# A change to a kernel

A Trainium2 kernel in Tile. Each change is traced through the code before it is run; then its result is given, and at the end why.

## The inputs

From the reference program:

~~~python
D_MODEL = 1024
BATCH = 1
SEQ = 1024
DEPTH = 1
CHUNK = 64
Q_BLOCK = 128
NORM_EPS = 1e-6
MLA_HEADS = 8
MLA_Q_RANK = 384
MLA_KV_RANK = 256
MLA_NOPE = 64
MLA_ROPE = 32
MLA_QK_DIM = MLA_NOPE + MLA_ROPE
MLA_V = 64
ROPE_THETA = 10000.0
FOX_HEADS = 8
FOX_HEAD_DIM = 64
FOX_WIDTH = FOX_HEADS * FOX_HEAD_DIM
SSM_HEADS = 16
SSM_HEAD_DIM = 64
SSM_INNER = SSM_HEADS * SSM_HEAD_DIM
SSM_GROUPS = 2
SSM_STATE = 128
SSM_CONV = 4
SSM_XBC = SSM_INNER + 2 * SSM_GROUPS * SSM_STATE
D_FF = 2816
FFN_CONV = 3
N_BRANCH = 3
MLA_OUT = MLA_HEADS * MLA_V
MLA_IN = MLA_Q_RANK + MLA_KV_RANK + MLA_ROPE
FOX_IN = 3 * FOX_WIDTH + FOX_HEADS
SSM_IN = SSM_INNER + SSM_XBC + SSM_HEADS
GATE_IN = N_BRANCH * D_MODEL
D_IN = MLA_IN + FOX_IN + SSM_IN + GATE_IN
kernel_name = "hybrid_mla_fox_ssd_gated_block"
~~~

The reference program's inputs, by name, type and shape:

~~~text
x: float32 [1, 1024, 1024]
positions: int32 [1, 1024]
norm_mix_g: float32 [1, 1024]
w_in: float32 [1, 1024, 7864]
b_gate: float32 [1, 3072]
mla_q_norm_g: float32 [1, 384]
mla_w_uq: float32 [1, 384, 768]
mla_kv_norm_g: float32 [1, 256]
mla_w_ukv: float32 [1, 256, 1024]
mla_q_gain: float32 [1, 96]
mla_k_gain: float32 [1, 96]
fox_q_gain: float32 [1, 64]
fox_k_gain: float32 [1, 64]
fox_b_f: float32 [1, 8]
ssm_conv_w: float32 [1, 4, 1536]
ssm_conv_b: float32 [1, 1536]
ssm_dt_bias: float32 [1, 16]
ssm_A_log: float32 [1, 16]
ssm_D: float32 [1, 16]
ssm_norm_g: float32 [1, 1024]
w_br_mla: float32 [1, 512, 1024]
w_br_fox: float32 [1, 512, 1024]
w_br_ssm: float32 [1, 1024, 1024]
w_out: float32 [1, 1024, 1024]
norm_ffn_g: float32 [1, 1024]
ffn_w_up: float32 [1, 1024, 5632]
ffn_conv_w: float32 [1, 3, 5632]
ffn_conv_b: float32 [1, 5632]
ffn_w_down: float32 [1, 2816, 1024]
~~~

## The kernel

This version passes the check below. Parts that the changes do not touch are left out, as marked.

~~~python
import math
from contextlib import ExitStack
import numpy as np
import concourse.bass as bass
import concourse.tile as tile
from concourse import mybir
from concourse.masks import make_identity
from concourse._compat import with_exitstack
F32 = mybir.dt.float32
F32R = mybir.dt.float32r
BF16 = mybir.dt.bfloat16
I32 = mybir.dt.int32
AF = mybir.ActivationFunctionType
ALU = mybir.AluOpType
AX = mybir.AxisListType.X
PSUM = bass.MemoryType.PSUM
DRAM = bass.MemoryType.DRAM
P = 128
D = 1024
S = 1024
NT = S // P
NK = D // P
EPS = 1e-6
MAGIC = 12582912.0
RSQRT_MAGIC = 0x5F3759DF
NEG = -1.0e30
C_Q, C_KV, C_FQ, C_F, C_Z, C_XBC, C_DT, C_G = 0, 384, 672, 2208, 2216, 3240, 4776, 4792
FF = 2816
NFF = FF // P
NFH = NFF // 2
def f32(ap):
    return ap.bitcast(F32)
@with_exitstack
def block_kernel(ctx: ExitStack, tc: tile.TileContext, x, positions, norm_mix_g, w_in, b_gate,
# ... lines 35 to 39 left out
    V, A, G, T, SY = nc.vector, nc.scalar, nc.gpsimd, nc.tensor, nc.sync
    def TP(name, bufs, **kw):
        if kw.get("space") != DRAM:
            kw["reuse_waits"] = "tile"
        return tc.tile_pool(name=name, bufs=bufs, **kw)
    cp = ctx.enter_context(TP("const", 1))
    phn = ctx.enter_context(ExitStack())
    hp = phn.enter_context(TP("hn", 1))
# ... lines 48 to 51 left out
    def const(shape, dt, name):
        return (cp if name in keep else cp2).tile(shape, dt, name=name, tag=name)
    def scratch(shape, name, dt=F32):
        return dp.tile(shape, dt, name=name, tag=name)
# ... lines 56 to 69 left out
    cp.tile([P, 8], F32, name="lead", tag="lead")
    rp0 = ctx.enter_context(TP("lead_r", 1, side="right"))
    rp0.tile([P, 24], F32, name="leadr", tag="leadr")
    ident = const([P, P], F32, "ident")
    make_identity(nc, ident)
    cp2.tile([P, 8], F32, name="lead2", tag="lead2")
    identb = const([P, P], BF16, "identb")
    G.tensor_copy(identb, ident)
    ones = const([P, P], F32, "ones")
    G.memset(ones, 1.0)
    tri = const([P, P], F32, "tri")
    G.affine_select(out=tri, in_=ones, compare_op=ALU.is_ge, fill=0.0, base=0,
                    pattern=[[1, P]], channel_multiplier=-1)
    strict = const([P, P], F32, "strict")
    G.affine_select(out=strict, in_=ones, compare_op=ALU.is_gt, fill=0.0, base=0,
                    pattern=[[-1, P]], channel_multiplier=1)
    mssd = const([P, 4, P], BF16, "mssd")
    G.memset(mssd, 0.0)
    G.affine_select(out=mssd, in_=mssd, compare_op=ALU.is_ge, fill=NEG, base=0,
                    pattern=[[0, 4], [1, P]], channel_multiplier=-1)
    mfox = const([P, P], BF16, "mfox")
    G.memset(mfox, 0.0)
    G.affine_select(out=mfox, in_=mfox, compare_op=ALU.is_ge, fill=NEG, base=0,
                    pattern=[[-1, P]], channel_multiplier=1)
    mmla = const([P, P], BF16, "mmla")
    G.memset(mmla, 0.0)
    G.memset(mmla[0:64, 64:128], NEG)
    def bcast(src, n, name, pool=None):
        t = (pool or cp2).tile([P, n], F32, name=name, tag=name, bufs=1)
        SY.dma_start(t, src.partition_broadcast(P))
        return t
    pc_g = const([P, 84], F32, "pc_g")
    pc_f1 = const([P, 88], F32, "pc_f1")
    pc_f2 = const([P, 88], F32, "pc_f2")
    pc_n = const([P, NK], F32, "pc_n")
    gq_col = const([96, 1], F32, "gq_col")
    gk_col = const([96, 1], F32, "gk_col")
    fq_col = const([P, 1], F32, "fq_col")
    fk_col = const([P, 1], F32, "fk_col")
    cnt = [0]
    def uid(s):
        cnt[0] += 1
        return f"{s}_{cnt[0]}"
    def split(h, l, src, he=None, le=None):
        he = he or A
        le = le or V
        i = A.activation(h, src, AF.Copy) if he is A else he.tensor_copy(h, src)
        return i, le.tensor_sub(l, src, f32(h))
    def rsqrt(pool, y, v, n):
        yi = pool.tile([P, n], I32, name=uid("rs_i"), tag="rs_i")
        V.tensor_single_scalar(yi, v.bitcast(I32), 1, op=ALU.logical_shift_right)
        V.tensor_scalar(y.bitcast(I32), yi, -1, RSQRT_MAGIC, op0=ALU.mult, op1=ALU.add)
        vh = pool.tile([P, n], F32, name=uid("rs_v"), tag="rs_v")
        V.tensor_scalar_mul(vh, v, -0.5)
        for _ in range(3):
            t = pool.tile([P, n], F32, name=uid("rs_t"), tag="rs_t")
# ... lines 126 to 131 left out
    def mm3(ps, lh, ll, rh, rl, nk):
        n = 3 * nk
        i = 0
        for k in range(nk):
            for a, b in ((lh, rh), (lh, rl), (ll, rh)):
                T.matmul(ps, a(k), b(k), start=(i == 0), stop=(i == n - 1))
                i += 1
    def alloc_hn():
        h = [hp.tile([P, NK, 512], F32R, name=uid("hnh"), tag=f"hnh{i}") for i in range(2)]
        l = [hp.tile([P, NK, 512], F32R, name=uid("hnl"), tag=f"hnl{i}") for i in range(2)]
        return h, l
    def norm_tile(pool, tag, spool, psp, xt, gbc, h, l, t, ptag):
        wide = t > 1
        if wide:
            xg = pool.tile([P, D], F32, name=uid("xg"), tag="xg", bufs=1)
            G.tensor_mul(xg, xt, gbc)
        xn = pool.tile([P, D], F32, name=uid("xn"), tag=tag)
        ss = spool.tile([P, 1], F32, name=uid("nss"), tag="nss")
        A.activation(xn, xt, AF.Square, accum_out=ss)
        v = spool.tile([P, 1], F32, name=uid("nv"), tag="nv")
        V.tensor_scalar(v, ss, 1.0 / D, EPS, op0=ALU.mult, op1=ALU.add)
        r = spool.tile([P, 1], F32, name=uid("nr"), tag="nr")
        rsqrt(spool, r, v, 1)
        if wide:
            A.activation(xn, xg, AF.Copy, scale=r)
        else:
            V.scalar_tensor_tensor(out=xn, in0=xt, scalar=r, in1=gbc, op0=ALU.mult, op1=ALU.mult)
        half, c0 = t // 4, (t % 4) * P
        for g in range(2):
            pt = psp.tile([P, 4, P], F32, name=uid("pt"), tag=ptag, bufs=2)
# ... lines 162 to 169 left out
    def tok(hl, t):
        half, c0 = t // 4, (t % 4) * P
        return lambda k: hl[half][:, k, c0:c0 + P]
    w_inv = w_in[0].rearrange("(k p) c -> p k c", p=P)
    small = const([P, NT, 24], F32, "small")
    pjp = ExitStack()
    psp = pjp.enter_context(TP("psb", 1, space=PSUM))
    def acc(name="acc", tag="mm"):
        return psp.tile([P, 512], F32, name=uid(name), tag=tag, bufs=4 if tag == "mm" else 2)
    def tps(shape=None):
        return psp.tile(shape or [P, 4, P], F32, name=uid("tp"), tag="tp", bufs=2)
    def rotary(rp):
        def rt():
            return rp.tile([P, NT, 16], F32, name=uid("rt"), tag="rt", bufs=8)
        def rts(a, m, b):
            o = rt()
            G.tensor_scalar(o, a, float(m), float(b), op0=ALU.mult, op1=ALU.add)
            return o
        def radd(a, b):
            o = rt()
            G.tensor_add(o, a, b)
            return o
        def rround(a, m):
            return rts(rts(a, m, MAGIC), 1.0, -MAGIC)
        pos_i = rp.tile([P, NT], I32, name="pos_i", tag="pos_i", bufs=1)
        SY.dma_start(pos_i, positions.rearrange("o (t p) -> p (o t)", p=P))
        pos_f = rp.tile([P, NT], F32, name="pos_f", tag="pos_f", bufs=1)
        tc.keep_in_program_order(G.tensor_copy(pos_f, pos_i))
        invt = rp.tile([P, 16], F32, name="invt", tag="invt", bufs=1)
# ... lines 199 to 201 left out
        ang = rt()
        G.tensor_mul(ang, pos_f.unsqueeze(2).to_broadcast([P, NT, 16]),
                     invt.unsqueeze(1).to_broadcast([P, NT, 16]))
        TWO_PI = 2.0 * math.pi
        def parts(c):
            p1 = round(c * 2.0 ** 8) / 2.0 ** 8
            p2 = round((c - p1) * 2.0 ** 19) / 2.0 ** 19
            return p1, p2, c - p1 - p2
        CP = parts(TWO_PI)
        def reduced(n, c):
            k = rround(n, c / TWO_PI)
            r = None
            for pc, p2 in zip(parts(c), CP):
                d = radd(rts(n, pc, 0.0), rts(k, -p2, 0.0))
                r = d if r is None else radd(r, d)
            return r
# ... lines 218 to 231 left out
        rc = rt()
        V.tensor_scalar(rc, r, lim, -lim, op0=ALU.min, op1=ALU.max)
        ra = rt()
        V.scalar_tensor_tensor(out=ra, in0=rc, scalar=-1.0, in1=rc, op0=ALU.mult, op1=ALU.max)
        hpi = rp.tile([P, 1], F32, name="hpi", tag="hpi", bufs=1)
        G.memset(hpi, math.pi / 2)
        A.activation(sin, rc, AF.Sin)
        A.activation(cos, ra, AF.Sin, bias=hpi, scale=-1.0)
    def columns(rp):
        pr = rp.tile([84, P], F32, name="pr_g", tag="pr", bufs=1)
# ... lines 242 to 244 left out
        pt = psp.tile([P, 84], F32, name="pcp", tag="tp", bufs=2)
        T.transpose(pt, pr, ident[0:84, 0:84])
        A.activation(pc_g, pt, AF.Copy, scale=0.5)
        for dst, srcs in ((pc_f1, (ffn_conv_w[:, 0, :], ffn_conv_w[:, 1, :])),
                          (pc_f2, (ffn_conv_w[:, 2, :], ffn_conv_b))):
            pr = rp.tile([88, P], F32, name=uid("pr_f"), tag="pr", bufs=1)
            for i, s in enumerate(srcs):
                SY.dma_start(pr[44 * i:44 * i + 44, :], s.rearrange("o (r p) -> (o r) p", p=P))
            pt = psp.tile([P, 88], F32, name=uid("pcp"), tag="tp", bufs=2)
            T.transpose(pt, pr, ident[0:88, 0:88])
            A.activation(dst, pt, AF.Copy)
        pr = rp.tile([NK, P], F32, name="pr_n", tag="prn", bufs=1)
        SY.dma_start(pr, ssm_norm_g.rearrange("o (r p) -> (o r) p", p=P))
        pt = psp.tile([P, NK], F32, name="pcn", tag="tp", bufs=2)
# ... lines 259 to 272 left out
    cos = chp.tile([P, NT, 16], F32, name="cos", tag="cos")
    sin = chp.tile([P, NT, 16], F32, name="sin", tag="sin")
    ssk = chp.tile([P, P], F32, name="ssk", tag="ssk")[:, 0:NT]
    krs = chp.tile([P, NT, 32], F32, name="krs", tag="krs")
    def four(n):
        return chp.tile([P, 4, 5, P], F32R, name=uid(n), tag=n)
# ... lines 279 to 282 left out
    with ExitStack() as p0:
# ... lines 284 to 288 left out
        def wsplit(pool, tag, shape, pieces):
            h = pool.tile(shape, F32R, name=tag + "h", tag=tag + "h", bufs=1)
            l = pool.tile(shape, F32R, name=tag + "l", tag=tag + "l", bufs=1)
            for k, c0, c1, srcs in pieces:
                raw = mp.tile([P, 1, 512], F32, name=uid("raw"), tag="raw", bufs=3)[:, 0, :]
                for a, b, src in srcs:
                    SY.dma_start(raw[:, a:b], src)
                split(h[:, k, c0:c1], l[:, k, c0:c1], raw[:, 0:c1 - c0])
            return h, l
        def load_x(t):
            xt = ap_.tile([P, D], F32, name=uid("xt"), tag="xt", bufs=3)
            SY.dma_start(xt, x[0, t * P:(t + 1) * P, :])
            xts.append(xt)
        w1h, w1l = (mp.tile([P, NK, 384], F32R, name=n, tag=n, bufs=1) for n in ("w1h", "w1l"))
        w2h, w2l = (mp.tile([P, NK, 312], F32R, name=n, tag=n, bufs=1) for n in ("w2h", "w2l"))
        def load_cols(k0, k1, c0=0, c1=672):
            if k1 <= 6:
                raw = wraw[k0 // 3][:, k0 % 3:k0 % 3 + k1 - k0, :]
            elif k1 == 7:
                raw = mp.tile([P, 1, 672], F32, name=uid("raw"), tag="sq", bufs=1)
            else:
                raw = mp.tile([P, 1, 512], F32, name=uid("raw"), tag="raw", bufs=3)[:, :, 0:c1 - c0]
            SY.dma_start(raw, w_inv[:, k0:k1, C_Q + c0:C_Q + c1])
            return k0, k1, c0, c1, raw
        def split_cols(k0, k1, c0, c1, raw):
            if c0 == 0:
                split(w1h[:, k0:k1, :], w1l[:, k0:k1, :], raw[:, :, 0:384])
            if c1 == 672:
                split(w2h[:, k0:k1, 0:288], w2l[:, k0:k1, 0:288], raw[:, :, 384 - c0:672 - c0])
# ... lines 318 to 322 left out
        rfd = mp.tile([P, NK, 24], F32, name="rfd", tag="rfd", bufs=1)
# ... lines 324 to 333 left out
        for t in range(NT):
# ... lines 335 to 347 left out
            sq = mp.tile([P, 672], F32, name=uid("sq"), tag="sq", bufs=1)
            ss = mp.tile([P, 2], F32, name=uid("ss"), tag="ss")
# ... lines 350 to 354 left out
            v = mp.tile([P, 2], F32, name=uid("v2"), tag="v2")
            V.tensor_scalar(v[:, 0:1], ss[:, 0:1], 1.0 / 384, EPS, op0=ALU.mult, op1=ALU.add)
            V.tensor_scalar(v[:, 1:2], ss[:, 1:2], 1.0 / 256, EPS, op0=ALU.mult, op1=ALU.add)
            r = mp.tile([P, 2], F32, name=uid("r2"), tag="r2")
            rsqrt(mp, r, v, 2)
            cn = mp.tile([P, 640], F32, name=uid("cn"), tag="cn", bufs=1)
# ... lines 361 to 379 left out
    def f32r_halves(w):
        return w.rearrange("p a b c -> p (a b c)")[:, 0:NK * 256].rearrange("p (k c) -> p k c", c=256)
    def load_v(h, l, c0):
        for k in range(0, NK, 2):
            raw = fvp.tile([P, 2, 256], F32, name=uid("raw"), tag="vr", bufs=2)
            SY.dma_start(raw, w_inv[:, k:k + 2, C_FQ + 1024 + c0:C_FQ + 1280 + c0])
            split(h[:, k:k + 2, :], l[:, k:k + 2, :], raw)
        return h, l
    def values(t, c0, vt):
        vh, vl = vcols[c0 // 256]
        p = acc("fxv", "mv")[:, 0:256]
        mm3(p, tok(hnh, t), tok(hnl, t), lambda k: vh[:, k, :], lambda k: vl[:, k, :], NK)
        split(vt[:, :, 0:64], vt[:, :, 64:128], p.rearrange("p (h d) -> p h d", d=64))
        SY.dma_start(fv_d[t * P:(t + 1) * P, c0 // 64:c0 // 64 + 4, :], f32(vt))
    raws = []
    def load512(c0):
        for k in range(0, NK, 2):
            if c0 == C_Z:
                raw = zrp.tile([P, 2, 512], F32, name=uid("raw"), tag="zr", bufs=4)
            else:
                raw = f32(fpl.tile([P, 2, 512], F32R, name=uid("raw"), tag=("wh", "wl")[k // 2 % 2]))
            SY.dma_start(raw, w_inv[:, k:k + 2, c0:c0 + 512])
            raws.append((k, raw))
    def heads_turn(t, qn, kn):
        for src, col, dsts in ((qn, gq_col, (q_h, q_l)), (kn, gk_col, (k_h, k_l))):
            for g in range(2):
# ... lines 406 to 408 left out
                sh = mp.tile([96, 4, P], F32R, name=uid("sh"), tag="sh")
                sl = mp.tile([96, 4, P], F32R, name=uid("sl"), tag="sl")
# ... lines 411 to 415 left out
    with ExitStack() as pm:
# ... lines 417 to 421 left out
        def rope(eng, dst, src, t, n):
            c = cos[:, t:t + 1, :].to_broadcast([P, n, 16])
            s = sin[:, t:t + 1, :].to_broadcast([P, n, 16])
            a, b = src[:, :, 0:16], src[:, :, 16:32]
            for op, o, u, w in ((eng.tensor_sub, dst[:, :, 0:16], c, s), (eng.tensor_add, dst[:, :, 16:32], s, c)):
                t1, t2 = (mp.tile([P, n, 16], F32, name=uid("rp"), tag=f"rp{i}_{n}", bufs=1) for i in (1, 2))
                eng.tensor_mul(t1, a, u)
                eng.tensor_mul(t2, b, w)
                op(o, t1, t2)
        vcols = [load_v(*(fvp.tile([P, NK, 256], F32R, name=n, tag=n) for n in ("vh", "vl")), 0)]
        for t in range(NT):
            if t == 5:
                vcols.append(load_v(*(f32r_halves(four(n)) for n in ("chA", "clA")), 256))
            qn = mp.tile([P, 8, 96], F32, name=uid("qn"), tag="qn")
            kv = mp.tile([P, 8, 64], F32, name=uid("kv"), tag="kv")
            vv = mp.tile([P, 8, P], F32R, name=uid("vv"), tag="vv", bufs=1)
# ... lines 438 to 453 left out
            sq = mp.tile([P, 8, 96], F32, name=uid("sq"), tag="sq", bufs=1)
            A.activation(sq, qn, AF.Square)
            ssq = mp.tile([P, 16], F32, name=uid("ssq"), tag="ssq")
            V.reduce_sum(ssq[:, 0:8], sq, axis=AX)
            kn = mp.tile([P, 8, 96], F32, name=uid("kn"), tag="kn")
# ... lines 459 to 461 left out
            vq = mp.tile([P, 16], F32, name=uid("vq"), tag="vq")
            V.tensor_scalar(vq, ssq, 1.0 / 96, EPS, op0=ALU.mult, op1=ALU.add)
            rq = mp.tile([P, 16], F32, name=uid("rq"), tag="rq")
# ... lines 465 to 467 left out
            qr = mp.tile([P, 8, 32], F32, name=uid("qr"), tag="qr", bufs=1)
            G.tensor_mul(qr, qn[:, :, 64:96], grq.unsqueeze(1).to_broadcast([P, 8, 32]))
            rope(G, qn[:, :, 64:96], qr, t, 8)
            krg = mp.tile([P, 1, 32], F32, name=uid("krg"), tag="krg", bufs=1)
            G.tensor_mul(krg, krs[:, t:t + 1, :], grk.unsqueeze(1))
            krr = mp.tile([P, 1, 32], F32, name=uid("krr"), tag="krr", bufs=1)
# ... lines 474 to 477 left out
        for i in range(NT + 3):
            values(i % NT, i // NT * 256, fvp.tile([P, 4, P], F32R, name=uid("fv"), tag="fv", bufs=2))
# ... lines 480 to 482 left out
        for t in range(3, NT):
            values(t, 256, zrp.tile([P, 4, P], F32R, name=uid("fv"), tag="fv", bufs=4))
# ... lines 485 to 487 left out
    def set512(n):
        return [xp.tile([P, NK, 512], F32R, name=uid(i), tag=f"{i}{n % 2}", bufs=1) for i in ("w5h", "w5l")]
    w5 = [set512(n) for n in (1, 0)][::-1]
    sets = [0]
    def split512():
        k, raw = raws.pop(0)
        if k == 0:
            sets[0] += 1
            if sets[0] > 2:
                w5.append(set512(sets[0] - 1))
        h, l = w5[sets[0] - 1]
        split(h[:, k:k + 2, :], l[:, k:k + 2, :], raw)
# ... lines 500 to 510 left out
    b24 = fp.tile([P, 24], F32, name="b24", tag="b24")
    SY.dma_start(b24[:, 0:8], fox_b_f[0].partition_broadcast(P))
    SY.dma_start(b24[:, 8:24], ssm_dt_bias[0].partition_broadcast(P))
    def ft(n, shape=(P, NT, 24), d=F32):
        return fp.tile(list(shape), d, name=n, tag=n)
# ... lines 516 to 518 left out
    def gate_sums():
        V.tensor_add(yv, small, b24.unsqueeze(1).to_broadcast([P, NT, 24]))
        V.scalar_tensor_tensor(out=yn, in0=yv, scalar=-1.0, in1=yv, op0=ALU.mult, op1=ALU.min)
# ... lines 522 to 531 left out
        V.scalar_tensor_tensor(out=q_, in0=q_, scalar=1.0, in1=s_, op0=ALU.add, op1=ALU.mult)
        V.tensor_scalar_max(mn[:, :, 8:24], yv[:, :, 8:24], 0.0)
        V.scalar_tensor_tensor(out=dt, in0=q_[:, :, 8:24], scalar=2.0, in1=mn[:, :, 8:24],
                               op0=ALU.mult, op1=ALU.add)
        V.tensor_scalar_min(mn[:, :, 0:8], yv[:, :, 0:8], 0.0)
        V.scalar_tensor_tensor(out=lf, in0=q_[:, :, 0:8], scalar=-2.0, in1=mn[:, :, 0:8],
                               op0=ALU.mult, op1=ALU.add)
# ... lines 539 to 543 left out
        V.scalar_tensor_tensor(out=dtA, in0=dt, scalar=-1.0,
                               in1=Ab.unsqueeze(1).to_broadcast([P, NT, 16]), op0=ALU.mult, op1=ALU.mult)
        dv = dtA.rearrange("p t h -> p (t h)")
        yield
        F = ft("F", (P, NT, 8))
# ... lines 549 to 555 left out
        Fh, Fl = (fpl.tile([8, S], F32R, name=n, tag="t4", bufs=4) for n in ("Fh", "Fl"))
# ... lines 557 to 565 left out
        neg = fp.tile([8, P], F32, name="neg", tag="neg")
# ... lines 567 to 588 left out
        ct = fp.tile([P, 2, P], F32R, name="ct", tag="ct")
        split(ct[:, 0, :], ct[:, 1, :], pt)
        SY.dma_start(cum_d.rearrange("a r s -> r a s"), f32(ct))
    with px:
        def down_sums(k):
            w1, w2, s12, s34 = (fpl.tile([P, 2, 512], F32, name=uid("ws"), tag="t4", bufs=4) for _ in range(4))
            for w, r in ((w1, k), (w2, k + NFH)):
                tc.keep_in_program_order(SY.dma_start(
                    w, ffn_w_down[0, r * P:r * P + P, :].rearrange("p (b c) -> p b c", b=2)))
            G.tensor_sub(s12[:, 0, :], w1[:, 1, :], w1[:, 0, :])
            G.tensor_sub(s34[:, 0, :], w2[:, 1, :], w1[:, 1, :])
            G.tensor_sub(s12[:, 1, :], w2[:, 1, :], s12[:, 0, :])
            G.tensor_sub(s34[:, 1, :], w2[:, 0, :], s12[:, 1, :])
            SY.dma_start(wsum_d[k, :, 0:2, :], s12)
            SY.dma_start(wsum_d[k, :, 2:4, :], s34)
# ... lines 604 to 606 left out
        def turned(which, t, qn):
# ... lines 608 to 611 left out
            sh = xp.tile([P, 4, P], F32R, name=uid("fsh"), tag="fsh", bufs=2)
            sl = xp.tile([P, 4, P], F32R, name=uid("fsl"), tag="fsl", bufs=2)
# ... lines 614 to 620 left out
        with tc.manual_schedule(engines={mybir.EngineType.PE, mybir.EngineType.DVE, mybir.EngineType.Activation}):
            for i, which in enumerate((3, 0, 1, 4)):
                wh, wl = w5[i]
                for t in range(NT):
# ... lines 625 to 637 left out
                    if which > 2:
                        th = xp.tile([P, 512], F32, name=uid("th"), tag="fsq")
                        A.activation(th, p, AF.Tanh, scale=0.5)
                        zt = xp.tile([P, 512], F32, name=uid("zt"), tag="fqn")
# ... lines 642 to 644 left out
                    else:
                        sq = xp.tile([P, 512], F32, name=uid("fsq"), tag="fsq")
                        A.activation(sq, p, AF.Square)
                        ss = xp.tile([P, 8], F32, name=uid("fss"), tag="fss")
                        V.reduce_sum(ss, sq.rearrange("p (h d) -> p h d", d=64), axis=AX)
                        v = xp.tile([P, 8], F32, name=uid("fv8"), tag="fv8")
                        V.tensor_scalar(v, ss, 1.0 / 64, EPS, op0=ALU.mult, op1=ALU.add)
                        r = xp.tile([P, 8], F32, name=uid("fr8"), tag="fr8")
                        rsqrt(xp, r, v, 8)
                        qn = xp.tile([P, 8, 64], F32, name=uid("fqn"), tag="fqn")
                        V.tensor_mul(qn, p.rearrange("p (h d) -> p h d", d=64),
                                     r.unsqueeze(2).to_broadcast([P, 8, 64]))
                        waiting.append((units, which, t, qn))
    pf.close()
    pjp.close()
    def load_w(pool, src, nk=NK, he=None, le=None):
        raw = pool.tile([P, nk, P], F32, name=uid("wr"), tag="wr")
        SY.dma_start(raw, src)
        h = pool.tile([P, nk, P], F32R, name=uid("wh"), tag="wh")
        l = pool.tile([P, nk, P], F32R, name=uid("wl"), tag="wl")
        split(h, l, raw, he, le)
        return h, l
# ... lines 667 to 670 left out
    def later(us, fn):
        h = [clk[0] + us, uid(""), fn]
        queue.append(h)
        return h
    def run_until(us):
        while queue:
            h = min(queue, key=lambda e: e[0])
            if h[0] > us:
                return
            queue.remove(h)
            h[2]()
    def force(h):
        if h is not None and any(e is h for e in queue):
            run_until(h[0])
    class Ring:
        def __init__(self, pool, shape, dt, tag, bufs):
            self.a = (pool, shape, dt, tag, bufs)
            self.last = []
        def get(self):
            pool, shape, dt, tag, bufs = self.a
            if len(self.last) >= bufs:
                force(self.last[-bufs][0])
            self.last.append([None])
            return pool.tile(shape, dt, name=uid(tag), tag=tag, bufs=bufs), self.last[-1]
# ... lines 695 to 697 left out
    def fill_load(c0):
        raw, rl = f_wr.get()
        SY.dma_start(raw, w_inv[:, :, c0:c0 + P])
        h, _ = f_wh.get()
        l, _ = f_wl.get()
        later(4.0, lambda: A.activation(h, raw, AF.Copy))
        rl[0] = later(5.3, lambda: V.tensor_sub(l, raw, f32(h)))
        return h, l, rl
# ... lines 706 to 708 left out
        def step(us, fn):
            h = later(t[0], fn)
            t[0] += us
            return h
        def tap(d, c0, c1):
            w = pc_g[:, 24 + 12 * (3 - d) + j:25 + 12 * (3 - d) + j]
            return lambda: V.scalar_tensor_tensor(out=a[:, c0:c1], in0=u[:, c0 - d:c1 - d], scalar=w,
                                                  in1=a[:, c0:c1], op0=ALU.mult, op1=ALU.add)
        def out(c0, c1):
            return lambda: V.scalar_tensor_tensor(out=u[:, c0:c1], in0=u[:, c0:c1], scalar=1.0, in1=a[:, c0:c1],
                                                  op0=ALU.add, op1=ALU.mult)
# ... lines 720 to 763 left out
    fill = all_fill()
    owed = [0.0]
    def advance(gen):
        c = next(gen, None)
        if c is not None:
            clk[0] += c
            run_until(clk[0])
        return c
    def merge(streams, fill_us):
        st = [[e[0], max(e[1], 0.01), 0.0, e[2] if len(e) > 2 else 0.0] for e in streams]
# ... lines 774 to 789 left out
    def load_head(pool, br, h):
        o = Head()
        o.br, o.h = br, h
        t = [pool.tile([P, S], F32R, name=uid(n), tag=n) for n in ("qk0", "qk1", "qk2", "qk3")]
# ... lines 794 to 804 left out
    def load_values(pool, o):
        o.vv = pool.tile([P, NT, P], F32R, name=uid("vv"), tag="vv")
        SY.dma_start(f32(o.vv), (v_d, fv_d)[o.br].rearrange("(t p) h c -> p t h c", p=P)[:, :, o.h, :])
    def row_chunks(i):
        n = i + 1
        if n <= 4:
            return [(0, n * P)]
        c = (n + 1) // 2 if n < 8 else 4
        return [(0, c * P), (c * P, n * P)]
# ... lines 814 to 844 left out
        def norm():
            if two:
                V.tensor_add(rs[:, 2:3], rs[:, 0:1], rs[:, 1:2])
            V.reciprocal(rs[:, 3:4], rs[:, 2:3] if two else rs[:, 0:1])
            G.tensor_scalar(p_[:, 0:n * P], p_[:, 0:n * P], rs[:, 3:4], 0.0, op0=ALU.mult, op1=ALU.add)
# ... lines 850 to 852 left out
    def scores(o, jp, pn):
        for i in (2 * jp, 2 * jp + 1):
            yield from score_row(o, i, pn)
    def values(o, jp, pn):
        po = o_acc[:, jp % 2, :]
        def pv(kp, th, tl):
            full = kp < jp
            k0, k1 = 2 * kp, 2 * kp + 1
            T.matmul(po, o.vv[:, k0, :], th[:, 0:256], start=kp == 0, stop=False)
            if full:
                T.matmul(po, o.vv[:, k1, :], th[:, 256:512], start=False, stop=False)
                T.matmul(po, o.vv[:, k1, :], tl[:, 256:512], start=False, stop=False)
            else:
                T.matmul(po[0:64, 128:256], o.vv[:, k1, 0:64], th[:, 256:384], start=False, stop=False)
                T.matmul(po[0:64, 128:256], o.vv[:, k1, 64:128], th[:, 256:384], start=False, stop=False)
                T.matmul(po[0:64, 128:256], o.vv[:, k1, 0:64], tl[:, 256:384], start=False, stop=False)
            T.matmul(po, o.vv[:, k0, :], tl[:, 0:256], start=False, stop=not full)
        def done():
            o1, l1 = a_o1.get()
            o2, l2 = a_o2.get()
            later(0.3, lambda: A.activation(o1, po[64:128, :], AF.Copy))
            o_last[jp % 2] = later(0.31, lambda: A.activation(o2, po[0:64, :], AF.Copy))
            def fin():
                V.tensor_add(o2, o2, o1)
                SY.dma_start(att_d[o.br][o.h * 64:o.h * 64 + 64, jp * 256:jp * 256 + 256], o2)
            l1[0] = l2[0] = later(2.2, fin)
        for _, rl in pn:
            force(rl[0])
        for kp in range(jp + 1):
# ... lines 882 to 891 left out
            pl[0] = later(c + 0.6, lambda th=th, tl=tl, pt=pt, off=off: V.tensor_sub(
                tl[:, :off], pt[:, :off], f32(th[:, :off])))
            pend.append((pv, kp, th, tl, pl, jp, done if kp == jp else None))
            yield c
            if len(pend) > PVLAG:
                run_pv()
                yield 0.44
    PVLAG = 2
    pend = []
    o_last = [None, None]
    def run_pv():
        pv, kp, th, tl, pl, jp, done = pend.pop(0)
        force(pl[0])
        if kp == 0:
            force(o_last[jp % 2])
        pv(kp, th, tl)
        if done is not None:
            done()
    def cost_s(jp, n=3):
        return sum(n * max(b - a, 256) / 2400 for i in (2 * jp, 2 * jp + 1) for a, b in row_chunks(i)) + 0.1
    def cost_v(jp):
        return 0.88 * jp + 0.33 + 0.39
    FILL_ATT = 1.0
    FILL_SSD = [11.0] * 8 + [11.0, 15.0]
    with ExitStack() as pt__:
        atp = pt__.enter_context(TP("atp", 2))
        psp = pt__.enter_context(TP("psa", 1, space=PSUM))
        atp_lead = atp.tile([P, 64], F32, name="lead4", tag="lead4", bufs=1)
# ... lines 920 to 926 left out
        o_acc = psp.tile([P, 2, 256], F32, name="o", tag="o")
        with tc.manual_schedule(engines={mybir.EngineType.PE, mybir.EngineType.DVE}):
# ... lines 929 to 934 left out
            for n in range(len(units) + 2):
                st, share = [], 0.0
                if n < len(units):
                    hn_, jp = units[n]
# ... lines 939 to 942 left out
                    pn = []
                    done.append((heads[hn_], jp, pn))
                    share += cost_s(jp)
                    st.append((scores(heads[hn_], jp, pn), cost_s(jp, len(heads[hn_].passes))))
                if n >= 2:
                    share += cost_v(done[n - 2][1])
                    st.append((values(*done[n - 2]), cost_v(done[n - 2][1])))
                merge(st, FILL_ATT * share)
            while pend:
                run_pv()
# ... lines 953 to 955 left out
    with ExitStack() as ps__:
# ... lines 957 to 962 left out
        for r in (0, 4):
            G.affine_select(out=ind, in_=ind, compare_op=ALU.not_equal, fill=-1.0, base=-r,
                            pattern=[[-1, 4], [0, P]], channel_multiplier=1)
        seg_r = [pool.tile([P, 4, P], F32R, name=f"segr{q}", tag=f"segr{q}", bufs=1) for q in range(4)]
        seg_l = [pool.tile([P, 4, P], F32R, name=f"segl{q}", tag=f"segl{q}", bufs=1) for q in range(2)]
        for t in seg_r:
            V.tensor_copy(t, ind)
        for t in seg_l:
            V.tensor_copy(t, ones.unsqueeze(1).to_broadcast([P, 4, P]))
        def seg_cols(c, q):
            SY.dma_start(f32(seg_r[q][8:10, :, :]), cum_d[:, 16 * c + 4 * q:16 * c + 4 * q + 4, :])
        def seg_rows(c):
            for a in range(2):
                SY.dma_start(f32(seg_l[c % 2][4 * a:4 * a + 4, :, :]),
                             cum_d[a, 16 * c:16 * c + 16, :].rearrange("(q h) s -> h q s", h=4))
        def load_bc(o, c):
            o.bc = pool.tile([P, 4, P], F32, name=uid("bc"), tag="bc", bufs=3)
            SY.dma_start(o.bc, xbc_d[8:12, :, c * P:c * P + P].rearrange("j p s -> p j s"))
        def load_xs(o, c):
            o.xs, _ = f_t4.get()
            o.xs = o.xs.rearrange("p (j s) -> p j s", j=8)
            SY.dma_start(o.xs, xbc_d[0:8, :, c * P:c * P + P].rearrange("j p s -> p j s"))
        def hb(t, c, hs=slice(0, 16)):
            return t[:, c, hs].unsqueeze(2).to_broadcast([P, hs.stop - hs.start, 64])
        def ssd_a(o, c):
            if c + 1 < NT:
                seg_rows(c + 1)
                load_bc(obj[c + 1], c + 1)
            xT = pool.tile([P, D], F32, name=uid("xT"), tag="xT", bufs=1)
            for g in range(2):
                pt = psp.tile([P, 512], F32, name=uid("stp"), tag="ts", bufs=2)
                for j in range(4):
                    T.transpose(pt[:, j * P:j * P + P], o.xs[:, 4 * g + j, :], ident)
                A.activation(xT[:, 512 * g:512 * g + 512], pt, AF.Copy)
                yield 0.44
            if c + 1 < NT:
                load_xs(obj[c + 1], c + 1)
            xv = xT.rearrange("p (h d) -> p h d", d=64)
            o.xdt = pool.tile([P, 16, 64], F32, name=uid("xdt"), tag="xdt")
            V.tensor_mul(o.xdt, xv, hb(dt, c))
            o.xdd = pool.tile([P, 16, 64], F32, name=uid("xdd"), tag="xdd", bufs=1)
            V.tensor_mul(o.xdd, xv, hb(dend, c))
            o.y = pool.tile([P, 16, 64], F32, name=uid("y"), tag="y", bufs=3)
            V.tensor_mul(o.y, xv, Db.unsqueeze(2).to_broadcast([P, 16, 64]))
            o.E = []
            o.bT = pool.tile([P, 2, P], F32, name=uid("bT"), tag="bT")
            for g in range(2):
                hs = slice(8 * g, 8 * g + 8)
                pcb = psp.tile([P, 512], F32, name=uid("pcb"), tag="seg", bufs=2)
                T.matmul(pcb[:, 0:P], o.bc[:, g, :], o.bc[:, 2 + g, :], start=True, stop=True)
                cbm = pool.tile([P, P], F32, name=uid("cbm"), tag="cbm")
                T.transpose(pcb[:, P:2 * P], o.bc[:, g, :], ident)
                V.tensor_mul(cbm, pcb[:, 0:P], tri)
                A.activation(o.bT[:, g, :], pcb[:, P:2 * P], AF.Copy)
                yield 0.33
                for q in range(2):
                    pse = psp.tile([P, 512], F32, name=uid("pse"), tag="seg", bufs=2)
                    T.matmul(pse, seg_l[c % 2][:, 2 * g + q, :], seg_r[2 * g + q].rearrange("r h i -> r (h i)"),
                             start=True, stop=False)
                    T.matmul(pse, identb, mssd.rearrange("p h i -> p (h i)"), start=False, stop=True)
                    if c + 1 < NT:
                        seg_cols(c + 1, 2 * g + q)
                    E = pool.tile([P, 4, P], F32, name=uid("E"), tag="E", bufs=8)
                    A.activation(E, pse.rearrange("p (h i) -> p h i", h=4), AF.Exp)
                    V.tensor_mul(E, E, cbm.unsqueeze(1).to_broadcast([P, 4, P]))
                    o.E.append(E)
                    yield 0.43
        def ssd_b(o, c, prev):
            zt, _ = f_t4.get()
            SY.dma_start(zt, z_d[c * P:c * P + P, :])
            for g in range(2):
                hs = slice(8 * g, 8 * g + 8)
                py = psp.tile([P, 8, 64], F32, name=uid("py"), tag="py", bufs=2)
                for q in range(2):
                    for hh in range(4):
                        T.matmul(py[:, 4 * q + hh, :], o.E[2 * g + q][:, hh, :],
                                 o.xdt[:, 8 * g + 4 * q + hh, :], start=True, stop=True)
                    if q == 0:
                        yield 0.88
                V.tensor_add(o.y[:, hs, :], o.y[:, hs, :], py)
                yield 0.88
                if prev is not None:
                    po = psp.tile([P, 512], F32, name=uid("pof"), tag="ts", bufs=2)
                    T.matmul(po, o.bc[:, 2 + g, :], prev.hst[:, hs, :], start=True, stop=True)
                    tmp = pool.tile([P, 8, 64], F32, name=uid("yo"), tag="yo", bufs=1)
                    V.tensor_mul(tmp, po.rearrange("p (h d) -> p h d", d=64), hb(ea, c, hs))
                    V.tensor_add(o.y[:, hs, :], o.y[:, hs, :], tmp)
                    yield 0.86
            if c + 1 < NT:
                o.hst = pool.tile([P, 16, 64], F32, name=uid("hst"), tag="hst")
                for g in range(2):
                    hs = slice(8 * g, 8 * g + 8)
                    ps_ = psp.tile([P, 512], F32, name=uid("pst"), tag="ts", bufs=2)
                    T.matmul(ps_, o.bT[:, g, :], o.xdd[:, hs, :], start=True, stop=True)
                    psv = ps_.rearrange("p (h d) -> p h d", d=64)
                    if prev is None:
                        V.tensor_copy(o.hst[:, hs, :], psv)
                    else:
                        V.tensor_mul(o.hst[:, hs, :], prev.hst[:, hs, :], hb(cdec, c, hs))
                        V.tensor_add(o.hst[:, hs, :], o.hst[:, hs, :], psv)
                    yield 0.86
            yf = o.y.rearrange("p h d -> p (h d)")
            V.scalar_tensor_tensor(out=yf, in0=yf, scalar=0.5, in1=zt, op0=ALU.mult, op1=ALU.mult)
            o.yT = pool.tile([P, 8, P], F32, name=uid("yT"), tag="yT", bufs=1)
            ss = pool.tile([P, 1], F32, name=uid("yss"), tag="yss")
            A.activation(o.yT.rearrange("p j s -> p (j s)"), yf, AF.Square, accum_out=ss)
            v = pool.tile([P, 1], F32, name=uid("yv1"), tag="yv1")
            V.tensor_scalar(v, ss, 1.0 / D, EPS, op0=ALU.mult, op1=ALU.add)
            r = pool.tile([P, 1], F32, name=uid("yr1"), tag="yr1")
            rsqrt(pool, r, v, 1)
            A.activation(yf, yf, AF.Copy, scale=r)
        def ssd_c(o, c):
            yf = o.y.rearrange("p h d -> p (h d)")
            for g in range(2):
                pt = psp.tile([P, 512], F32, name=uid("stp"), tag="ts", bufs=2)
                for j in range(4):
                    T.transpose(pt[:, j * P:j * P + P], yf[:, (4 * g + j) * P:(4 * g + j + 1) * P], ident)
                A.activation(o.yT[:, 4 * g:4 * g + 4, :], pt.rearrange("p (j s) -> p j s", j=4), AF.Copy)
                yield 0.44
            SY.dma_start(ys_d[:, :, c * P:c * P + P].rearrange("j p s -> p j s"), o.yT)
        with tc.manual_schedule(engines={mybir.EngineType.PE}):
            obj = {c: Head() for c in range(NT)}
            load_bc(obj[0], 0)
            seg_rows(0)
            for q in range(4):
                seg_cols(0, q)
            load_xs(obj[0], 0)
            merge([], 10.0)
            for c in range(NT + 2):
                st = []
                if c < NT:
                    st.append((ssd_a(obj[c], c), 3.26))
                if 0 <= c - 2 < NT:
                    st.append((ssd_c(obj[c - 2], c - 2), 0.88, 0.6 if c <= NT else 0.9))
                if 0 <= c - 1 < NT:
                    st.append((ssd_b(obj[c - 1], c - 1, obj.get(c - 2)), 6.6, 0.25 if c < NT else 0.1))
                merge(st, FILL_SSD[c])
            for _ in range(4):
                if advance(fill) is None:
                    break
    mix.close()
    with ExitStack() as pe_:
        mgs = [pe_.enter_context(TP(f"mg{i}", 1)) for i in range(4)]
        mp_ = pe_.enter_context(TP("mgp", 1))
        psp = pe_.enter_context(TP("pse", 6, space=PSUM))
        merged = [mgs[j // 2].tile([P, S], F32, name=f"mg{j}", tag=f"mg{j}") for j in range(NK)]
        while advance(fill) is not None:
            pass
        run_until(clk[0] + 100.0)
        mh, ml = alloc_hn()
        for b, wsrc, nk in ((1, w_br_fox, 4), (0, w_br_mla, 4), (2, w_br_ssm, 8)):
            ah, al = [], []
            for k in range(nk):
                raw = fpl.tile([P, S], F32, name=uid("ar"), tag="t4", bufs=4)
                SY.dma_start(raw, ys_d[k] if b == 2 else att_d[b][k * P:k * P + P, :])
                h = mp_.tile([P, S], F32R, name=uid("ah"), tag="ah", bufs=8)
                l = mp_.tile([P, S], F32R, name=uid("al"), tag="al", bufs=8)
                if b == 2:
                    A.activation(h, raw, AF.Copy, scale=pc_n[:, k:k + 1])
                    V.scalar_tensor_tensor(out=l, in0=raw, scalar=pc_n[:, k:k + 1], in1=f32(h),
                                           op0=ALU.mult, op1=ALU.subtract)
                else:
                    split(h, l, raw)
                ah.append(h)
                al.append(l)
            wv = wsrc[0].rearrange("(k p) c -> p k c", p=P)
            for j in range(NK):
                wh, wl = load_w(fpl, wv[:, :, j * P:j * P + P], nk)
                g = fpl.tile([P, S], F32, name=uid("gl"), tag="t4", bufs=4)
                SY.dma_start(g, g_d[b][j])
                for half in range(2):
                    hs = slice(512 * half, 512 * half + 512)
                    ps = psp.tile([P, 512], F32, name=uid("ybr"), tag="half")
# ... lines 1136 to 1142 left out
                    if b == 2:
                        V.tensor_add(m, m, g[:, hs])
                        i0 = A.activation(mh[half][:, j, :], m, AF.Copy, scale=0.5)
                        i1 = V.scalar_tensor_tensor(out=ml[half][:, j, :], in0=m, scalar=0.5,
                                                    in1=f32(mh[half][:, j, :]), op0=ALU.mult, op1=ALU.subtract)
# ... lines 1148 to 1152 left out
    def whl():
        turn[0] += 1
        pool, bufs = (fp3, 1) if turn[0] % 3 == 0 else (fpl, 2)
        return (pool.tile([P, NK, P], F32R, name=uid(n), tag=n, bufs=bufs) for n in ("wh", "wl"))
    pt3 = ExitStack()
    t3p = pt3.enter_context(TP("t3p", 1, side="right"))
    T3f = t3p.tile([P, 4, 512], F32, name="T3f", tag="T3f")
    psp = ctx.enter_context(TP("psf", 1, space=PSUM))
    h2h, h2l = mh, ml
    def norm2(t, xt):
        xn = fpl.tile([P, D], F32, name=uid("xn"), tag="t4", bufs=4)
        ss = t3p.tile([P, 1], F32, name=uid("nss"), tag="nss", bufs=2)
        A.activation(xn, xt, AF.Square, accum_out=ss)
        v = t3p.tile([P, 1], F32, name=uid("nv"), tag="nv", bufs=2)
        V.tensor_scalar(v, ss, 1.0 / D, EPS, op0=ALU.mult, op1=ALU.add)
        r = t3p.tile([P, 1], F32, name=uid("nr"), tag="nr", bufs=2)
        rsqrt(t3p, r, v, 1)
        V.scalar_tensor_tensor(out=xn, in0=xt, scalar=r, in1=gff, op0=ALU.mult, op1=ALU.mult)
# ... lines 1171 to 1173 left out
        for g in range(2):
            pt = psp.tile([P, 4, P], F32, name=uid("pt"), tag="mm", bufs=2)
            for j in range(4):
                k = 4 * g + j
                T.transpose(pt[:, j, :], xn[:, k * P:(k + 1) * P], ident)
            pts.append(pt)
            if half == 0 or g == 1:
                hs = h2h[half][:, 4 * g:4 * g + 4, cs]
                A.activation(hs, pt, AF.Copy)
                V.tensor_sub(h2l[half][:, 4 * g:4 * g + 4, cs], pt, f32(hs))
        if half == 1:
            b12 = xrp.tile([P, 4, P], F32, name=uid("b12"), tag="b12", bufs=1)
# ... lines 1186 to 1194 left out
    def raws(i):
        out_ = []
        if i % 2 and i > 1:
            two = t3p.tile([P, 2, NK, P], F32, name=uid("wr2"), tag="T3f")
        for n, j in enumerate((i, i + NFF)):
            if i % 2 and i > 1:
                raw = two[:, n]
            else:
                raw = fpl.tile([P, NK, P], F32, name=uid("wr"), tag="wr", bufs=2)
            SY.dma_start(raw, upv[:, :, j * P:j * P + P])
            out_.append(raw)
        return out_
    def halves(raw, n=NK):
        if n == 4:
            h, l = (upb.tile([P, n, P], F32R, name=uid(t), tag=t) for t in ("h22", "l22"))
        else:
            h, l = whl()
        split(h, l, raw)
        return h, l
    def product(ps, hl, k0, rh, rl, first=True):
        n = 0
        for k in range(4):
            h, l = hl[0][:, k0 + k, :], hl[1][:, k0 + k, :]
            for a, b in ((h, rh[k]), (h, rl[k]), (l, rh[k])):
                T.matmul(ps, a, b, start=first and n == 0, stop=n == 11, skip_group_check=not first)
                n += 1
    def bank(name):
        return psp.tile([P, 512], F32, name=uid(name), tag="up", bufs=6)
    pairs = list(range(NFF))
    FIRST = 4
# ... lines 1225 to 1230 left out
    for nh in range(2):
        hl = []
        for kk in range(2):
            h, l = (ops[4 if nh else 2 * kk + i].tile([P, 4, 512], F32R, name=uid(n), tag=f"{n}{nh}{kk}")
                    for i, n in enumerate(("woh", "wol")))
            hl.append((h, l))
            for k in range(0, 4, 2):
                late = nh == 0 and kk == 1
                raw = fpl.tile([P, 2, 512], F32, name=uid("raw"), tag="t4" if late else "wr", bufs=4 if late else 2)
# ... lines 1240 to 1253 left out
    FORDER = (1, 2, 0, 3)
    units = [(t, nh) for nh in range(2) for t in range(3)] + [(t, nh) for t in range(3, NT) for nh in range(2)]
    head = [psp.tile([P, 512], F32, name=uid("wo"), tag="up", bufs=6) for _ in range(3)]
    def wo_part(p, t, nh, k0, k1):
        th, tl = tok(mh, t), tok(ml, t)
        for k in range(k0, k1):
            for i, (a, b) in enumerate(((th(k), oh[nh][k]), (th(k), ol[nh][k]), (tl(k), oh[nh][k]))):
                T.matmul(p, a, b, start=k == 0 and i == 0, stop=k == NK - 1 and i == 2)
    for t in range(3):
        wo_part(head[t], t, 0, 0, 4)
    for t, nh in units:
        ns = slice(512 * nh, 512 * nh + 512)
        if nh == 0 and 4 <= t < 4 + FIRST:
# ... lines 1267 to 1270 left out
            else:
                raw = fpl.tile([P, NK, P], F32, name=uid("wr"), tag="t4", bufs=4)
                SY.dma_start(raw, upv[:, :, pairs[n] * P:pairs[n] * P + P])
            first[n] = halves(raw) if n < 3 else raw
        if nh == 0:
            x2r[t] = xrp.tile([P, D], F32, name=uid("x2"), tag="x2", bufs=4)
            SY.dma_start(x2r[t], x[0, t * P:(t + 1) * P, :])
        early = nh == 0 and t < 3
        p = head[t] if early else psp.tile([P, 512], F32, name=uid("wo"), tag="up", bufs=6)
# ... lines 1280 to 1285 left out
    def rows(t, k0):
        return [t[:, k0 + k, :] for k in range(4)]
# ... lines 1288 to 1290 left out
    def p1(n):
        a_[n] = bank("ua")
        product(a_[n], first[n], 0, *B11)
# ... lines 1294 to 1299 left out
    def sums(ri, rj):
        S12 = upb.tile([P, NK, P], F32, name=uid("S12"), tag="S12")
        G.tensor_add(S12[:, 0:4, :], rj[:, 0:4, :], rj[:, 4:8, :])
        G.tensor_sub(S12[:, 4:8, :], S12[:, 0:4, :], ri[:, 0:4, :])
        S34 = upb.tile([P, NK, P], F32, name=uid("S34"), tag="S34")
        G.tensor_sub(S34[:, 0:4, :], ri[:, 0:4, :], rj[:, 0:4, :])
        G.tensor_sub(S34[:, 4:8, :], ri[:, 4:8, :], S12[:, 4:8, :])
        return S12, S34
    def keep_p1(n):
        done_[n] = upb.tile([P, S], F32, name=uid("cg"), tag="cg", bufs=FIRST)
        A.activation(done_[n][:, 512:], a_[n], AF.Copy)
    def p2(n):
        product(a_[n], first[n], 4, *B21, first=False)
        A.activation(done_[n][:, 0:512], a_[n], AF.Copy)
# ... lines 1314 to 1319 left out
    cbh = cbp.tile([P, 12, 512], F32R, name="cbh", tag="cbh")
    cbl = cbp.tile([P, 12, 512], F32R, name="cbl", tag="cbl")
# ... lines 1322 to 1324 left out
    def t_split(t):
        for k in range(4):
            i = A.activation(t[0][k], tf[k], AF.Copy)
            if t is not T3:
                tc.keep_in_program_order(i)
            V.tensor_sub(t[1][k], tf[k], f32(t[0][k]))
    def t_sums(second):
        for k in range(4):
            if second:
                V.tensor_add(tf[k], tf[k], f32(B11[0][k]))
                V.tensor_add(tf[k], tf[k], f32(B11[1][k]))
            else:
                V.tensor_sub(tf[k], f32(B21[0][k]), tf[k])
                V.tensor_add(tf[k], tf[k], f32(B21[1][k]))
    def tmp(name, bufs=1):
        return upa.tile([P, 512], F32, name=uid(name), tag=name, bufs=bufs)
    def finish_pair(i, cg, cv):
        av = []
        for j, c in ((i, cg), (i + NFF, cv)):
            a = fpl.tile([P, S], F32, name=uid("fa"), tag="t4", bufs=4)
# ... lines 1345 to 1360 left out
    cv = fpl.tile([P, S], F32, name=uid("cv"), tag="t4", bufs=4)
# ... lines 1362 to 1377 left out
    for n, i in list(enumerate(pairs))[1:]:
# ... lines 1379 to 1382 left out
        else:
            hA = halves(ri)
            cg = upb.tile([P, S], F32, name=uid("cg"), tag="cg", bufs=FIRST)
# ... lines 1386 to 1415 left out
        X = tmp("X", 2)
        V.tensor_add(X, b0, e1)
        product(d0, h22, 0, *T4, first=False)
        cv = fpl.tile([P, S], F32, name=uid("cv"), tag="t4", bufs=4)
        if not early:
            A.activation(cg[:, 0:512], a0, AF.Copy)
        Y = tmp("Y")
# ... lines 1423 to 1433 left out
    def ablock(r, c, k):
        return act_d[k + NFH * c, :, 512 * r:512 * r + 512]
    EARLY, LAST = 3, 3
    dr, sp = [None], [None]
    kept = {}
    def load_step(n):
        name, k = steps[n // NFH], n % NFH
        early = n < EARLY
        if early:
            h, l = (e.rearrange("p k s -> p (k s)") for e in whl())
            raw = fpl.tile([P, S], F32, name=uid("dr"), tag="wr" if n < 2 else "t4", bufs=2 if n < 2 else 4)
        else:
            h, l = (dr[0].tile([P, S], F32R, name=uid("dr"), tag=t, bufs=5) for t in ("dh", "dl"))
            raw = dr[0].tile([P, S + 512], F32, name=uid("dr"), tag="dr", bufs=5)
        x0, w0, *x1 = (raw[:, 512 * i:512 * i + 512] for i in range(2 if early else 3))
        src = raw[:, 0:S]
        if name == "P5":
            kept[k] = sp[0].tile([P, S], F32, name=uid("sk"), tag=f"sk{k}")
# ... lines 1452 to 1476 left out
    def group(name):
        out_ = []
        for m in range(4):
            tg, bf = ("mm", 2) if m < 2 and name != "P5" else ("up", 6)
            out_.append(psp.tile([P, 512], F32, name=uid("dn"), tag=tg, bufs=bf))
        return out_
    def residual(m, r, c):
        t = ep.tile([P, 512], F32, name=uid("x2"), tag="x2", bufs=8)
        SY.dma_start(t, x2_d[4 * r + m, :, 512 * c:512 * c + 512])
        return t
    def store(t, m, r, c):
        r0 = 512 * r + m * P
        SY.dma_start(out[0, r0:r0 + P, 512 * c:512 * c + 512], t)
    X_ = [ep.tile([P, 512], F32, name=f"dX{m}", tag=f"dX{m}") for m in range(4)]
    Y_ = [ep.tile([P, 512], F32, name=f"dY{m}", tag=f"dY{m}") for m in range(4)]
# ... lines 1492 to 1542 left out
_INS = ['x', 'positions', 'norm_mix_g', 'w_in', 'b_gate', 'mla_q_norm_g', 'mla_w_uq', 'mla_kv_norm_g',
# ... lines 1544 to 1546 left out
_OUTS = [((1, 1024, 1024), 'float32')]
def kernel(**inputs):
# ... lines 1549 to 1554 left out
    for name in _INS:
        a = np.ascontiguousarray(inputs[name])
        arrays[f"in_{name}_dram"] = a
        args.append(nc.dram_tensor(f"in_{name}_dram", a.shape, _mybir.dt.from_np(a.dtype), kind="ExternalInput").ap())
    for i, (shape, dtype) in enumerate(_OUTS):
        d = _mybir.dt.from_np(np.dtype(dtype))
        args.append(nc.dram_tensor(f"out_{i}_dram", shape, d, kind="ExternalOutput").ap())
# ... lines 1562 to 1566 left out
~~~

## The check

Each version is built for the chip and then run in the instruction-level simulator with its race detector on. The run must end, and the outputs must be finite and agree with the reference within bounds. A version can fail by a data race, a semaphore race, a deadlock, NaN or inf, wrong values, a read of memory that it has not written, or a refusal by the build. The simulator fills memory that was never written with NaN and refuses most reads of bytes that still belong to an earlier tile. Tile gives a tile its slot at its first write; tiles of one tag take their slots in the order in which the code first writes them, while other ready work may be reordered; a deadlock over slots is found when the kernel is built.

## Change 1, to the kernel above

~~~diff
--- before.py
+++ after.py
@@ -83,10 +83,6 @@
     strict = const([P, P], F32, "strict")
     G.affine_select(out=strict, in_=ones, compare_op=ALU.is_gt, fill=0.0, base=0,
                     pattern=[[-1, P]], channel_multiplier=1)
-    mssd = const([P, 4, P], BF16, "mssd")
-    G.memset(mssd, 0.0)
-    G.affine_select(out=mssd, in_=mssd, compare_op=ALU.is_ge, fill=NEG, base=0,
-                    pattern=[[0, 4], [1, P]], channel_multiplier=-1)
     mfox = const([P, P], BF16, "mfox")
     G.memset(mfox, 0.0)
     G.affine_select(out=mfox, in_=mfox, compare_op=ALU.is_ge, fill=NEG, base=0,
@@ -1018,15 +1014,15 @@
                 for q in range(2):
                     pse = psp.tile([P, 512], F32, name=uid("pse"), tag="seg", bufs=2)
                     T.matmul(pse, seg_l[c % 2][:, 2 * g + q, :], seg_r[2 * g + q].rearrange("r h i -> r (h i)"),
-                             start=True, stop=False)
-                    T.matmul(pse, identb, mssd.rearrange("p h i -> p (h i)"), start=False, stop=True)
+                             start=True, stop=True)
                     if c + 1 < NT:
                         seg_cols(c + 1, 2 * g + q)
                     E = pool.tile([P, 4, P], F32, name=uid("E"), tag="E", bufs=8)
                     A.activation(E, pse.rearrange("p (h i) -> p h i", h=4), AF.Exp)
-                    V.tensor_mul(E, E, cbm.unsqueeze(1).to_broadcast([P, 4, P]))
+                    V.scalar_tensor_tensor(out=E, in0=E, scalar=1.0, in1=cbm.unsqueeze(1).to_broadcast([P, 4, P]),
+                                           op0=ALU.min, op1=ALU.mult)
                     o.E.append(E)
-                    yield 0.43
+                    yield 0.22
         def ssd_b(o, c, prev):
             zt, _ = f_t4.get()
             SY.dma_start(zt, z_d[c * P:c * P + P, :])
~~~

### Trace

1. The diff, in order.
 - Hunk 1 removes const tile `mssd` (BF16, [128, 4, 128], 1024 bytes per partition), its memset and its `affine_select`.
 - Hunk 2a: the first matmul into `pse` (tag `seg`, 2 bufs, one 2 KiB bank) becomes `start=True, stop=True`. The `identb` by `mssd` matmul goes.
 - Hunk 2b: `V.tensor_mul(E, E, cbm)` becomes `scalar_tensor_tensor` with min against 1.0, then mult by the broadcast `cbm`.
 - Hunk 2c: the yield falls from 0.43 to 0.22.

2. Does any printed reader of `mssd` survive? Its only printed use is the removed matmul. `identb` is still written by `G.tensor_copy(identb, ident)`. The list `keep` is left out; a leftover string there would only be compared by `name in keep`. Space shrinks by 1024 bytes.

3. Is `pse` fully written? The remaining matmul has moving operand `seg_r[2g+q]` flattened to 512 columns, and stationary operand `seg_l[c % 2][:, 2g+q, :]` of 128 columns, so it covers 128 partitions by 512 fp32, one bank. With `start=True`, the Trainium skill's PSUM page says that the bits are cleared and the data overwritten. Nothing accumulates afterwards, so one matmul is a complete group. The Exp reads exactly those bytes, and Tile supplies its wait on the matmul.

4. Which entries did the mask protect? `mssd` kept 0 where i - p >= 0 and put -1e30 where i < p. `tri` uses the same condition, `pattern=[[1, P]], channel_multiplier=-1`, with fill 0. Hence `cbm = pcb * tri` is zero exactly on the masked entries. For p=0 every i is kept; for p=64, i from 64; for p=127, only i=127. All four heads in E use the same [128,128] mask through `unsqueeze(1)`.

5. What does the unmasked exponent hold? The entry is cum_i - cum_p, from the -1 indicator rows against the cum rows of `seg_l`, and the ones rows against the cum rows of `seg_r`. `dtA` is -dt times `Ab`; dt is a softplus. If `Ab` is positive, cum falls with the index: kept entries are at most 0, and masked entries are positive. Exp of a masked entry can be large. Above about 88 it is +inf; the ScalarE page gives +Inf for exp of +Inf, and the preceding sum is finite.

6. Does that inf become NaN? With the old multiply, inf times 0 would. The new instruction evaluates `(E min 1.0) * cbm`: min(inf, 1) = 1, then 1 * 0 = 0. A finite large value also becomes 1 and then 0. No NaN arises from the min, because the exponent is finite and thus E is not NaN. The remaining doubt is whether a checker objects to an intermediate inf in E. The stated condition is on outputs, and the input ranges of dt and A are not printed. This remains a risk and is not a demonstrated fault.

7. Are kept values altered? For i >= p the true E is at most 1. On the diagonal the difference is zero up to split rounding, so a value slightly above 1 clips to 1, which is nearer the truth. The old mask added an exact 0 there. Values agree.

8. Is the new operand set legal? E is in SBUF, F32, [128, 4, 128]; `cbm` is SBUF F32 broadcast over the middle dimension; both start at partition 0. The scalar 1.0 is an immediate. Output equals in0 with an identical pattern. Two tensor inputs use both read ports, so the split-half mode that endangers partial overlap is not in play. `cbm` is written by `V.tensor_mul(cbm, pcb[:, 0:P], tri)` before the q loop.

9. Does the removed matmul carry a wait that others need? `seg_cols(c + 1, 2g+q)` overwrites rows 8 and 9 of `seg_r`; its DMA must follow the first matmul, and that reader still exists. Tile orders it on that read. Slot reuse of `seg`: `pcb` at g=0, `pse` q=0, `pse` q=1, `pcb` at g=1. Each reuse waits on the Exp, or on the mul and copy, of an earlier `seg` tile; all of those depend only on earlier PE work.

10. Can the shorter yield create a cycle? The total of `ssd_a` goes from 3.26 to 0.88 + 0.66 + 0.88 = 2.42, while the stream cost stays 3.26. `merge` is partly left out, so the exact interleave is unavailable. Each `ts` and `seg` tile is filled and its readers issued before a yield. `E` has 8 slots: chunk c+1 takes four while `ssd_b` of c reads the other four, and chunk c+2 starts in a later `merge`. `bc` with 3 slots holds c-1, c, c+1. `Ring.get` forces the delayed reader before reuse, so a slower `clk` does not strand one. The `t4` interleave with `fill` is partly unseen; no printed line shows a cycle.

11. Weighing: the riskiest access is the read of E with possible inf. It is closed for outputs by `op0=ALU.min` before `op1=ALU.mult`. Two smaller risks remain: an objection to inf on the way, and the changed pacing around `t4`. The forecast is a pass.

Verdict before the run: it passes the check (chance of passing: 73 in 100).

### Result

The version produced NaN or inf.

~~~text
NonfiniteError: dt.float32@pse_3792_11284_set:[[512, 128], [1, 512]]_acted has 14967 nonfinite elements, 22.83782958984375%
~~~

## Trying a fix

Steps 5 and 6 found this: 14967 of the 65536 elements of the [128, 512] Exp result from `pse_3792_11284` are nonfinite, and `ALU.min` acts only after that result is checked. The clamp must precede Exp, at 0, without restoring `mssd`.

~~~diff
--- before.py
+++ after.py
@@ -1019,7 +1019,7 @@
                         seg_cols(c + 1, 2 * g + q)
                     E = pool.tile([P, 4, P], F32, name=uid("E"), tag="E", bufs=8)
-                    A.activation(E, pse.rearrange("p (h i) -> p h i", h=4), AF.Exp)
-                    V.scalar_tensor_tensor(out=E, in0=E, scalar=1.0, in1=cbm.unsqueeze(1).to_broadcast([P, 4, P]),
-                                           op0=ALU.min, op1=ALU.mult)
+                    V.tensor_scalar_min(E, pse.rearrange("p (h i) -> p h i", h=4), 0.0)
+                    A.activation(E, E, AF.Exp)
+                    V.tensor_mul(E, E, cbm.unsqueeze(1).to_broadcast([P, 4, P]))
                     o.E.append(E)
                     yield 0.22
~~~

Exponents are at most 0, so Exp stays finite and the zeros of `cbm` remove the masked entries. Kept entries are unchanged apart from positive rounding clipped to 0. `E` now gets its slot from VectorE, still in code order and with eight slots; no space is added. Remaining risks are a slot deadlock from the altered dependencies and a later fault in the shortened pacing that the first stop hid. Both look small, since the earlier version was built. Chance of passing: 88 in 100.

The patched version passed the check.

The run confirms that the clamp at 0 before `AF.Exp` passes with `mssd` and its matmul still gone; the patched version was not run on a chip. It cures the overflow. The clip fused into the multiply is given up for a separate VectorE instruction between the matmul and Exp. "Kept entries are unchanged" rests on `Ab` being positive, which is made on left-out lines.

## Why change 1 failed

The rule comes from the message: an activation's result must itself be finite, whatever a later instruction makes of it. Before the change, the `identb` by `mssd` matmul added -1e30 to the entries i < p inside `pse`, so Exp gave 0 there. By the code's arithmetic the outputs should be unharmed, and the objection is the simulator's check on the intermediate value; this was not run on a chip.

The trace in hindsight. Step 6 went wrong. It derived an infinite E and then set it aside with "The stated condition is on outputs", although the check lists "NaN or inf" among the failures without limiting it to outputs. It did raise the doubt "whether a checker objects to an intermediate inf in E", but put it down as "a risk and is not a demonstrated fault".

Step 5 found the sign and the threshold but made no estimate: 88 over up to 127 steps needs a mean decay of about 0.7 per step, a plausible size for a softplus times `Ab`, though the input values are not printed. Step 11 called the objection a smaller risk, and held the riskiest access closed by `op0=ALU.min`, which closes only the final product.

The NaN arithmetic in step 6, the legality in step 8 and the sum 2.42 in step 10 hold. The patched version keeps the yield of 0.22 and the stream cost of 3.26 and passes, so the pacing that step 10 left in doubt builds and runs.

To carry over. When an additive mask before an exponential is replaced by a clip or a zero multiply after it, bound the exponent on the masked entries, because this check judges the activation's own result.
